# A change to a kernel

A Trainium2 kernel in raw Bass. Each change is traced through the code before it is run; then its result is given, and at the end why.

## The inputs

From the reference program:

~~~python
D_MODEL = 1024
BATCH = 1
SEQ = 512
DEPTH = 2
N_MEM = 256
XA_HEADS = 4
XA_HD = D_MODEL // XA_HEADS
W_A = D_MODEL
H_A = 8
HD_A = W_A // H_A
CONV_A = 4
C_RG = 8.0
W_B = D_MODEL // 2
POOL_WINDOWS = (2, 4, 8, 16)
G_B = len(POOL_WINDOWS)
HD_B = W_B // G_B
IN_AB = 2 * W_A + W_B
OUT_AB = W_A + W_B
CONV_C = 31
D_FF = 3 * D_MODEL
CONV_F = 3
EPS = 1e-6
N_EVEN = (DEPTH + 1) // 2
N_ODD = DEPTH // 2
DEPTH_2 = 1
GRID_W = 64
HEAD_DIM = 64
RWKV_HEADS = 8
RWKV_WIDTH = RWKV_HEADS * HEAD_DIM
DECAY_RANK = 64
ICLR_RANK = 64
GATE_RANK = 128
NA_HEADS = 8
NA_WIDTH = NA_HEADS * HEAD_DIM
NA_MAX_WIN_ROWS = 8
NA_WIN_COLS = 16
N_GROUPS = 4
EXPERTS_PER_GROUP = 8
N_EXPERTS = N_GROUPS * EXPERTS_PER_GROUP
D_EXPERT = 256
TOP_K_IN_GROUP = 2
RMS_EPS = 1e-6
GN_EPS = 64e-5
NEG_INF = -1e30
RWKV_COLS = 3 * RWKV_WIDTH + 2 * DECAY_RANK + 2 * ICLR_RANK + GATE_RANK
NA_COLS = 3 * NA_WIDTH
GATE_COLS = 2 * D_MODEL
IN_COLS = RWKV_COLS + NA_COLS + GATE_COLS
def setup_inputs(seed=0):
    out = dict(first_inputs(seed))
    for name, value in second_inputs(seed + 1).items():
        if name != "x":
            out[name + "_2"] = value
    return out
def setup_inputs(seed=0):
    import zlib
    import numpy as np
    out = dict(_drawn_inputs(seed))
    spreads = {}
    factors = {'a_gate_x_b': 4.694,
     'a_gate_a_b': 8.0,
     'c_b_pw1': 3.386,
     'c_ln_b': 3.149,
     'xa_norm': 4.07,
     'xa_mem_norm': 2.908,
     'lnx_g_2': 2.937,
     'lnx_b_2': 6.447,
     'q_gain_2': 8.0,
     'k_gain_2': 8.0,
     'rpb_2': 7.654,
     'b_gate_2': 8.0,
     'b_router_group_2': 46.943,
     'b_router_expert_2': 3.135}
    for name, (base, spread) in spreads.items():
        noise = np.random.default_rng([zlib.crc32(name.encode()), seed]).standard_normal(out[name].shape)
        drawn = base * np.exp(spread * noise) if base else spread * noise
        out[name] = __import__('jax').numpy.asarray(drawn.astype(out[name].dtype))
    for name, factor in factors.items():
        out[name] = (out[name] * factor).astype(out[name].dtype)
    return out
~~~

## The kernel

This version passes the check below. Parts that the changes do not touch are left out, as marked.

~~~python
import itertools
import math
from contextlib import ExitStack
import numpy as np
import concourse.bass as bass
from concourse import mybir
F32 = mybir.dt.float32
F32R = mybir.dt.float32r
U8 = mybir.dt.uint8
U32 = mybir.dt.uint32
ALU = mybir.AluOpType
ACT = mybir.ActivationFunctionType
AX_X = mybir.AxisListType.X
P = 128
D = 1024
S = 512
KT = D // P
# ... lines 18 to 20 left out
XA_HD = D // XA_HEADS
D_FF = 3 * D
# ... lines 23 to 28 left out
HEAD = 64
# ... lines 30 to 32 left out
N_EXPERTS = N_GROUPS * PER_GROUP
D_EXPERT = 256
CHUNK = 64
SPARE = 2 * S // P - 1
BLOCKS = N_EXPERTS + SPARE
WIDE, ROWS_AHEAD = 4, 3
# ... lines 39 to 58 left out
def _columns():
    at, n = {}, 0
    for key, _, _ in _vector_names():
        at[key] = n
        n += _WIDTH.get(key, 1024) // P
    for key, taps, width in (("a_conv_w", CONV_A, D), ("c_dw_w", CONV_C, D),
                             ("f_dw_w0", CONV_F, D_FF), ("f_dw_w1", CONV_F, D_FF)):
        at[key] = n
        n += taps * width // P
    for key in ("q_gain", "k_gain"):
        at[key] = n
# ... lines 70 to 96 left out
def _consts():
# ... lines 98 to 100 left out
    for g, w in enumerate(POOL_WINDOWS):
# ... lines 102 to 117 left out
def _expert_consts():
    p = np.arange(P)
    c = {"before_less_one": (p[:, None] < p[None, :]) - 1.0, "one32": np.ones((P, 32)),
# ... lines 121 to 125 left out
         "place": np.broadcast_to(np.arange(P), (P, P)), "block_id": np.broadcast_to(np.arange(BLOCKS), (P, BLOCKS)),
# ... lines 127 to 132 left out
        half = 1 << l
# ... lines 134 to 137 left out
    at, n = {}, 0
    for k, v in arrays.items():
        at[k] = (n, v.shape[1])
# ... lines 141 to 146 left out
    def mark(self, *event):
        self.count += self.step
        assert self.value.get(event, self.count) == self.count, event
        self.value[event] = self.count
        return self.sem, self.step
    def at(self, *event):
        return self.sem, (self.value.get(event, self.step) if Line.counting else self.value[event])
    def now(self):
        return self.sem, self.count
# ... lines 156 to 161 left out
    def then_inc(self, *args):
        return self
    def wait_ge(self, *args):
        return self
def build(nc, stream, vectors, consts, rconsts, x_in, mem_in, gates_w, group_w, lora_w,
# ... lines 167 to 169 left out
    def line(name, step=1):
        lines.append(Line(stack.enter_context(nc.semaphore(name)), step))
        return lines[-1]
    def dma_line(name):
        return line(name, 16)
# ... lines 175 to 200 left out
    place = {what: n for n, what in enumerate(plan)}
# ... lines 202 to 328 left out
    with ExitStack() as ph:
        e_rcol = sb(ph, "e_rstd_col", [P, 4])
        e_rb = sb(ph, "e_router_b", [P, 36])
        ec_at, n_ec = _places(_expert_consts())
        e_c = sb(ph, "e_constants", [P, n_ec])
        e_wide = sb(ph, "e_w_raw", [P, WIDE, UNIT])
        e_h_row = sb(ph, "e_h_row", [P, ROWS_AHEAD, D])
        with ExitStack() as under:
            e_place = sb(under, "e_at_place", [P, 8, P])
        e_h_hi, e_h_lo = sb(ph, "e_h_hi", [P, 2, KT, P], F32R), sb(ph, "e_h_lo", [P, 2, KT, P], F32R)
        e_y_row = sb(ph, "e_y_row", [P, 2, D])
        e_he = sb(ph, "e_he", [P, 2, D_EXPERT])
        e_he_hi, e_he_lo = sb(ph, "e_he_hi", [P, 2, 2, P], F32R), sb(ph, "e_he_lo", [P, 2, 2, P], F32R)
        e_small = sb(ph, "e_routing", [P, 1424])
        e_index = sb(ph, "e_index", [P, 8 + BLOCKS + 3 * SPARE], U32)
    second_half.close()
    def ring(n):
        return ring1 if n < mixers_at else ring2
    def unit(n, cols):
        return [ring(n)[part][n % SLOTS][:, :].rearrange("p (k c) -> p k c", c=cols) for part in ("hi", "lo")]
    vec_load, const_load = dma_line("vectors_load"), dma_line("consts_load")
    x_load = [dma_line(f"x_load{i}") for i in range(4)]
    raw_load = [dma_line(f"w_raw{i}_load") for i in range(RAW)]
    w_hi, w_lo = line("w_hi_rounded"), line("w_lo_left")
    pe_norm, act_norm, dve_norm = line("pe_norm_sums"), line("act_norm"), line("dve_norm")
    pool_norm = line("pool_square_sums")
    pe_ab, act_ab, dve_ab = line("pe_ab"), line("act_ab"), line("dve_ab")
    gw_load = [dma_line(f"ab_gate_w{i}") for i in range(2)]
    group_load = dma_line("ab_group_w_load")
    pe_xa, act_xa, dve_xa, pool_xa = line("pe_xa"), line("act_xa"), line("dve_xa"), line("pool_xa")
    mem_load = [dma_line(f"xa_mem_load{i}") for i in range(2)]
    pe_f, act_f, dve_f = line("pe_ffn"), line("act_ffn"), line("dve_ffn")
    pe_c, act_c, dve_c = line("pe_conformer"), line("act_conformer"), line("dve_conformer")
    dve_final = line("dve_final_norm")
    x_spilled = [dma_line(f"x_spill_store{i}") for i in range(2)]
    p_store = [dma_line(f"p_store{i}") for i in range(STAGES)]
    pe_p, act_p, dve_p = line("pe_second"), line("act_second"), line("dve_second")
    rw_const_load = dma_line("rw_loads")
    rkv_load = [[dma_line(f"rw_load{i}{m}") for m in range(3)] for i in range(3)]
    ya_store, yb_store = dma_line("ya_store"), dma_line("yb_store")
    pe_kk, act_kk, dve_kk = line("pe_kk"), line("act_kk"), line("dve_kk")
    pe_rw = [line(f"pe_rwkv{d}") for d in range(2)]
    act_rw = [line(f"act_rwkv{d}") for d in range(2)]
    dve_rw = [line(f"dve_rwkv{d}") for d in range(2)]
    pool_rw = [line(f"pool_rwkv{d}") for d in range(2)]
    pe_tail, act_tail, dve_tail = line("pe_tail"), line("act_tail"), line("dve_tail")
    pe_na, act_na, dve_na = line("pe_na"), line("act_na"), line("dve_na")
    na_v_load = [dma_line(f"na_v_load{i}") for i in range(2)]
    na_qk_load = [dma_line(f"na_qk_load{c}") for c in range(2)]
    na_bias_load = [dma_line(f"na_bias{a}") for a in range(2)]
    pe_mix, act_mix, dve_mix = line("pe_mix"), line("act_mix"), line("dve_mix")
    x_reload = dma_line("x_reload")
    y_reload = [dma_line(f"y_reload{i}") for i in range(2)]
    gate_reload = [dma_line(f"gate_reload{i}") for i in range(4)]
    pe_e, act_e, dve_e = line("pe_experts"), line("act_experts"), line("dve_experts")
    e_const_load = dma_line("e_loads")
    RAWS = RAW + WIDE
    e_raw_load = [dma_line(f"e_raw_load{i}") for i in range(RAWS)]
    e_spare_load = [dma_line(f"e_spare_load{i}") for i in range(RAWS)]
    e_hi, e_lo = line("e_hi_rounded"), line("e_lo_left")
# ... lines 389 to 395 stand in the diff
        b = bank_turn[0] % 7
        assert bank_of.get(name, b) == b, name
        bank_turn[0] += 1
        if bank_freed[b]:
            T.wait_ge(*bank_freed[b][0].at(*bank_freed[b][1]))
        bank_freed[b] = (freed_by, event)
        bank_of[name] = b
        return bank[b]
    def held(*name):
        return bank[bank_of[name]]
    unit_end = {}
    def new_splits(n):
        first = 0 if n < mixers_at else mixers_at
        limit = mixers_at if n < mixers_at else n_units
        if n == first:
            return range(n, n + 2) if n else range(0)
        if n == mixers_at + 1:
            return range(n + 1, n + 3)
        return range(n + SLOTS - 1, min(n + SLOTS, limit))
    def sp_load_unit(Y, n):
        Y.dma_start(ring(n)["raw"][n % RAW][:, :], stream[n]).then_inc(*raw_load[n % RAW].mark(n))
    def sp_take(Y, n):
        for m in (list(range(SLOTS)) if n == 0 else []) + list(new_splits(n)):
            if m + RAW < (mixers_at if n < mixers_at else n_units):
                Y.wait_ge(*w_lo.at(m))
                sp_load_unit(Y, m + RAW)
    def act_split(A, m):
        A.wait_ge(*raw_load[m % RAW].at(m))
        if m >= SLOTS and m - SLOTS in unit_end:
            A.wait_ge(*unit_end[m - SLOTS][0].at(*unit_end[m - SLOTS][1]))
        A.activation(ring(m)["hi"][m % SLOTS][:, :], ring(m)["raw"][m % RAW][:, :], ACT.Copy).then_inc(*w_hi.mark(m))
    def dve_split(V, m):
        V.wait_ge(*w_hi.at(m))
        V.tensor_tensor(ring(m)["lo"][m % SLOTS][:, :], ring(m)["raw"][m % RAW][:, :],
                        ring(m)["hi"][m % SLOTS][:, :].bitcast(F32), ALU.subtract).then_inc(*w_lo.mark(m))
    def act_take(A, n):
        for m in new_splits(n):
            act_split(A, m)
    def dve_take(V, n):
        for m in new_splits(n):
            dve_split(V, m)
    def matmul(T, out_ap, lhsT, rhs, first=True, last=True):
        return T.matmul(out_ap, lhsT, rhs, start=first, stop=last, skip_group_check=True)
    def split_matmul(T, out_ap, l_hi, l_lo, r_hi, r_lo, first, last):
        matmul(T, out_ap, l_hi, r_hi, first, False)
        matmul(T, out_ap, l_hi, r_lo, False, False)
        return matmul(T, out_ap, l_lo, r_hi, False, last)
    def project(T, n, cols, c, acts, tiles, b, done, event, ready=None, width=S, rest=None):
        hi, lo = unit(n, cols)
        T.wait_ge(*w_lo.at(n))
        for i, k in enumerate(tiles):
            if rest and k not in rest:
                continue
            if ready:
                T.wait_ge(*ready(k))
            mm = split_matmul(T, b[:, 0:width], hi[:, i, c * P:(c + 1) * P], lo[:, i, c * P:(c + 1) * P],
                              acts[0][:, k, :], acts[1][:, k, :], i == 0, i == len(tiles) - 1)
        mm.then_inc(*done.mark(*event))
        unit_end[n] = (done, event)
    def stt(V, out_ap, in0, scalar, in1, op0, op1):
        return V.scalar_tensor_tensor(out=out_ap, in0=in0, scalar=scalar, in1=in1, op0=op0, op1=op1)
    def ts(V, out_ap, a, s1, s2, op0, op1=None):
# ... lines 458 to 490 left out
    def dve_norm_tile(V, i, j, x_ready):
        V.wait_ge(*x_ready)
        if i == 6:
            V.wait_ge(*act_norm.at(7, "hi", j))
            stt(V, xg_of(7)[1][:, j, :], x[:, j, :], both_gains[:, j:j + 1], xg_of(7)[0][:, j, :].bitcast(F32),
                ALU.mult, ALU.subtract).then_inc(*dve_norm.mark(7, "lo", j))
        elif NORMS[i] is not None:
            V.wait_ge(*act_norm.at(i, "hi", j))
            stt(V, xg_of(i)[1][:, j, :], x[:, j, :], vcol(NORMS[i], j), xg_of(i)[0][:, j, :].bitcast(F32),
# ... lines 500 to 530 left out
    def act_norm_root(A, i):
        A.wait_ge(*pe_norm.at(i, "sum"))
        A.activation(root[:, :], bank[7][:, :], ACT.Sqrt, scale=1.0 / D, bias=const("eps")).then_inc(
# ... lines 534 to 539 left out
    def pe_out(T, units, cols, acts, tiles, done, tag, i=None, ready=None, opened=None, after=None):
        for u, n in enumerate(units):
            for c in range(cols // P):
                j = u * cols // P + c
# ... lines 544 to 547 left out
                project(T, n, cols, c, acts, tiles, b, done, (*tag, j), ready if j == 0 else None, rest=rest)
# ... lines 549 to 552 left out
    def act_out(A, units, cols, added, tag, i, xg_free, square_free, beside=None, after=None, taken=0):
        for u, n in enumerate(units):
# ... lines 555 to 558 left out
            for c in range(cols // P):
                j = u * cols // P + c
# ... lines 561 to 565 left out
    def dve_out(V, units, cols, done, added, tag, i=None, bias=None, beside=None, after=None, taken=0):
        for u, n in enumerate(units):
# ... lines 568 to 571 left out
            for c in range(cols // P):
                j = u * cols // P + c
# ... lines 574 to 576 left out
                else:
                    stt(V, x[:, j, :], held(*tag, j)[:, :], vcol(bias, j), x[:, j, :], ALU.add, ALU.add).then_inc(
# ... lines 579 to 633 left out
    def sp_mixer(Y):
# ... lines 635 to 645 left out
        for u, n in enumerate(units_of("ab_out_a", 4)):
            sp_xa_mem(Y, 0, u)
            sp_take(Y, n)
    def pe_mixer(T):
# ... lines 650 to 669 left out
        def open_out():
            for j in range(ab_open):
# ... lines 672 to 674 left out
                cols = slice((j % 2) * P, (j % 2 + 1) * P)
                b = take_bank(T, ("xa", j), dve_ab, "xa", j)
                for k in range(4):
                    T.wait_ge(*dve_ab.at("y_lo", k))
                    split_matmul(T, b[:, :], hi[:, k, cols], lo[:, k, cols], ab_y_hi[:, k, :], ab_y_lo[:, k, :],
# ... lines 680 to 784 left out
    def dve_decay(V):
# ... lines 786 to 808 left out
        stt(V, decay_e, decay_e, 2.0, decay_n, ALU.mult, ALU.add).then_inc(*dve_ab.mark("d7"))
# ... lines 810 to 812 left out
    def dve_mixer(V):
        def head(h):
# ... lines 815 to 820 left out
            for k in range(CONV_A - 1):
# ... lines 822 to 824 left out
                stt(V, ab_xr[:, i, s:], ab_zr[:, i, 0:S - s], ab_tap(h)(k), ab_xr[:, i, s:], ALU.mult,
# ... lines 826 to 839 left out
        def pool(g):
# ... lines 841 to 853 left out
            stt(V, src, src, 1.0 / POOL_WINDOWS[g], u, ALU.mult, ALU.subtract).then_inc(*dve_ab.mark("mean", g))
# ... lines 855 to 866 left out
        def multipliers(mine):
            for h in mine:
# ... lines 869 to 873 left out
                stt(V, ab_mult[h], ab_tmp[2][:, :], 1.0, ab_mult[h], ALU.add, ALU.mult).then_inc(
# ... lines 875 to 970 left out
    def dve_xa_mem(V, l, u):
        m = xa[l]
        for k in (2 * u, 2 * u + 1):
            V.wait_ge(*act_xa.at(l, "m_hi", k))
            stt(V, m["m_lo"][:, k, :], xa_mem[:, k % 2, :], vcol(f"xa_mem_norm{l}", k),
# ... lines 976 to 1007 left out
    def act_xa_begin(A, l):
        act_take(A, place[(f"wk{l}", 0)])
        A.wait_ge(*pe_xa.at(l, "mem_sum"))
        A.activation(xa_m_rstd[:, :], held(l, "mem_sum")[:, 0:N_MEM], ACT.Sqrt, scale=1.0 / D,
# ... lines 1012 to 1017 left out
    def xa_units(l):
        return [n for n, (name, _) in enumerate(plan) if name in (f"wk{l}", f"wq{l}", f"wv{l}", f"wo{l}")]
# ... lines 1020 to 1022 left out
    def pe_xa_stage(T, l):
# ... lines 1024 to 1029 left out
        def values(u):
# ... lines 1031 to 1033 left out
            for t in range(2):
                b = take_bank(T, (l, "v", u, t), dve_xa, l, "v", u, t)
                rows = slice(t * P, (t + 1) * P)
                for k in range(KT):
                    mm = split_matmul(T, b[:, 0:2 * P], m["m_hi"][:, k, rows], m["m_lo"][:, k, rows],
# ... lines 1039 to 1220 left out
    def dve_ffn(V, l):
# ... lines 1222 to 1226 left out
        for p in range(3):
            for j in range(KT):
# ... lines 1229 to 1234 left out
                for k in range(CONV_F - 1):
# ... lines 1236 to 1238 left out
                    stt(V, m["g"][:, s, sh:], m["z"][:, s, 0:S - sh], f_tap(l, ch)(k), m["g"][:, s, sh:], ALU.mult,
# ... lines 1240 to 1256 left out
    def sp_conformer(Y):
        for n in units_of("pw1", KT):
            sp_take(Y, n)
        for u, n in enumerate(units_of("pw2", 4)):
            sp_xa_mem(Y, 1, u)
            sp_take(Y, n)
    def pe_conformer(T):
# ... lines 1264 to 1271 left out
        for j in range(KT):
# ... lines 1273 to 1276 left out
            for m, k in enumerate(c_order):
# ... lines 1278 to 1282 left out
                moved = slice(C_PAD - odd, C_PAD + S - sh)
# ... lines 1284 to 1298 left out
    def act_conformer(A):
        n_diag = 0
        taps = slice(col["c_dw_w"], col["c_dw_w"] + KT * CONV_C)
# ... lines 1302 to 1331 left out
        A.activation(c_mu[:, :], held("c_mean")[:, :], ACT.Copy, scale=1.0 / D).then_inc(*act_c.mark("mean"))
# ... lines 1333 to 1338 left out
        A.activation(c_mu[:, :], held("c_var")[:, :], ACT.Sqrt, scale=1.0 / D, bias=const("eps")).then_inc(
# ... lines 1340 to 1347 left out
    def dve_conformer(V):
        V.wait_ge(*normed(3))
        n_last = -1
        taps = slice(col["c_dw_w"], col["c_dw_w"] + KT * CONV_C)
# ... lines 1352 to 1364 left out
        for j in range(KT):
# ... lines 1366 to 1369 left out
            stt(V, c_t1[:, i, :], c_t1[:, i, :], vcol("c_b1", j), c_t2[:, i, :], ALU.add, ALU.mult).then_inc(
                *dve_c.mark("glu", j))
            V.wait_ge(*act_c.at("last_tap", j))
            for k in range(CONV_C_PE, CONV_C - 1):
                s = CONV_C - 1 - k
                V.wait_ge(*dve_c.now())
                stt(V, c_h[:, j, s:], c_t1[:, i, 0:S - s], c_tap(j)(k), c_h[:, j, s:], ALU.mult, ALU.add).then_inc(
# ... lines 1377 to 1394 left out
        for j in range(KT + 1):
            if j < KT:
                stt(V, c_h[:, j, :], c_h[:, j, :], vcol("c_ln_g", j), c_t1[:, 0, :], ALU.mult, ALU.mult).then_inc(
# ... lines 1398 to 1410 left out
    def act_final(A):
        A.wait_ge(*act_norm.at(6, "root"))
        A.activation(square[:, 0, :], root[:, :], ACT.Square, scale=float(np.sqrt(D * EPS))).then_inc(
            *act_norm.mark(7, "eps"))
        A.wait_ge(*dve_final.at("sum"))
        A.activation(square[:, 1, :], square[:, 0, :], ACT.Sqrt, scale=1.0 / D).then_inc(*act_norm.mark(7, "root"))
    def dve_final_norm(V):
# ... lines 1418 to 1423 left out
        for j in range(KT):
# ... lines 1425 to 1427 left out
            stt(V, x[:, j, :], x[:, j, :], vcol("final", j), root[:, :], ALU.mult, ALU.mult).then_inc(
# ... lines 1429 to 1438 left out
    def sp_second(Y):
# ... lines 1440 to 1459 left out
        for u, n in enumerate(units_of("na_v", 2)):
# ... lines 1461 to 1463 left out
        for u, n in enumerate(units_of("na_qk", 4) + units_of("gate_a", 4) + units_of("gate_b", 4)):
# ... lines 1465 to 1470 left out
    def pe_second(T, first):
        for s, (name, u, c, _) in enumerate(p_shifts):
# ... lines 1473 to 1480 left out
        for u in range(2):
# ... lines 1482 to 1484 left out
            for t in range(4):
                rows = slice(t * P, (t + 1) * P)
                b = take_bank(T, ("nav", u, t), dve_p, "out", P_V + 4 * u + t)
                for k in range(KT):
                    mm = split_matmul(T, b[:, 0:2 * P], ring1["xg"][0][:, k, rows], ring1["xg"][1][:, k, rows],
# ... lines 1490 to 1496 left out
        for i, (t, c) in enumerate(qk_tiles):
# ... lines 1498 to 1512 left out
    def act_second(A, first):
        A.wait_ge(*x_spilled[0].at("x"))
        for s, (name, u, c, mu) in enumerate(p_shifts):
# ... lines 1516 to 1534 left out
        for k, (t, c) in enumerate(qk_tiles):
# ... lines 1536 to 1555 left out
    def dve_second(V, first):
# ... lines 1557 to 1563 left out
        for s, (name, u, c, mu) in enumerate(p_shifts):
# ... lines 1565 to 1572 left out
            stt(V, dst[:, 1:], z[:, 0:S - 1], vcol("mu_prev", mu), dst[:, 1:], ALU.mult, ALU.add).then_inc(
                *dve_p.mark("previous", s))
            V.wait_ge(*dve_p.now())
            stt(V, dst[:, 0:S - 1], z[:, 1:], vcol("mu_next", mu), dst[:, 0:S - 1], ALU.mult, ALU.add).then_inc(
# ... lines 1577 to 1588 left out
        def qk_out(t, c):
# ... lines 1590 to 1594 left out
            stt(V, dst, dst, p_gain8[:, :] if c == 0 else vcol("k_gain"), square[:, c, :], ALU.mult,
                ALU.mult).then_inc(*dve_p.mark("out", i))
        for k, (t, c) in enumerate(qk_tiles):
# ... lines 1598 to 1656 left out
    def half_rows(e):
        return slice(e * CHUNK, (e + 1) * CHUNK)
# ... lines 1659 to 1662 left out
    def fours(q):
        return slice(4 * q, 4 * q + 4)
# ... lines 1665 to 1768 left out
    def pe_parts(T):
# ... lines 1770 to 1781 left out
        def direction(t, d):
# ... lines 1783 to 1788 left out
            for m, (name, low) in enumerate((("lw", wl), ("a", al))):
# ... lines 1790 to 1798 left out
            def products(name, lhs, rhs, freed_by, freed):
                for q in range(2):
                    b = take_bank(T, (name, t, d, q), freed_by, freed, t, q)
                    for i in range(4):
                        for e in range(2):
                            rows, c = half_rows(q ^ e), half_rows(2 * i + e)
                            mm = matmul(T, b[half_rows(e), i * HEAD:(i + 1) * HEAD], lhs[rows, c], rhs[rows, c])
# ... lines 1806 to 1868 left out
            for par in range(2):
                hc = slice(par * HEAD, (par + 1) * HEAD)
                for c in range(8):
                    i, rows, b = c // 2, slice((c % 2) * HEAD, (c % 2 + 1) * HEAD), b_eo[c % 2]
                    o, o2 = slice(i * HEAD, (i + 1) * HEAD), slice((4 + i) * HEAD, (5 + i) * HEAD)
                    matmul(T, b[hc, o], UW[rows, par, i, HEAD:P], tokB[rows, i, hc])
                    matmul(T, b[hc, o2], tokB[rows, i, hc], UW[rows, par, i, 0:HEAD], True, False)
                    mm = matmul(T, b[hc, o2], tokK[rows, i, hc], rw_tokV[rows, i, hc], False, True)
# ... lines 1877 to 1900 left out
            for step in range(7):
# ... lines 1902 to 1905 left out
                for par in range(2):
                    hc = slice(par * HEAD, (par + 1) * HEAD)
# ... lines 1908 to 1913 left out
            for c in range(8):
                for par in range(2):
                    hc = slice(par * HEAD, (par + 1) * HEAD)
                    o = slice(c * CHUNK, (c + 1) * CHUNK)
# ... lines 1918 to 2112 left out
    def dve_parts(V):
# ... lines 2114 to 2124 left out
        def direction(t, d):
# ... lines 2126 to 2149 left out
            V.tensor_tensor(t3, t2, t0, ALU.subtract).then_inc(*done.mark("before", t))
# ... lines 2151 to 2166 left out
            stt(V, A_, A_, -1.0, kk, ALU.mult, ALU.mult).then_inc(*done.mark("A", t))
# ... lines 2168 to 2229 left out
                V.tensor_tensor(St[:, c_next, :], held("S", t, d, step)[:, 0:HEAD], N_[:, c, :], ALU.add).then_inc(
                    *done.mark("S", t, step))
            yield
        def tail(t):
# ... lines 2234 to 2236 left out
            stt(V, ksum, ksum, vcol("r_k", t), r_, ALU.mult, ALU.mult).then_inc(*dve_tail.mark("rk", t))
# ... lines 2238 to 2241 left out
            stt(V, yt, held("tail_sum", t)[:, :], -1.0 / HEAD, yt, ALU.mult, ALU.add).then_inc(
# ... lines 2243 to 2257 left out
            stt(V, yt, yt, vcol("lnx_g", t), ksum, ALU.mult, ALU.add).then_inc(*dve_tail.mark("scaled", t))
# ... lines 2259 to 2263 left out
        def attention():
            for u in range(8):
                yield
                for i in na_order:
                    st = na_stat[:, i, 0:4]
                    at = 2 - 2 * (i % 2)
                    rows = na_bias[:, i // 2, at:at + 8, :].rearrange("p m k -> p (m k)")
# ... lines 2271 to 2275 left out
                    V.tensor_tensor(na_score[:, i, :], held("na_s", u, i)[:, :], rows, ALU.add).then_inc(
# ... lines 2277 to 2332 left out
    def sp_combine(Y):
        for side, name in enumerate(("o_rwkv", "o_na")):
# ... lines 2335 to 2345 left out
    def pe_combine(T):
        for side, name in enumerate(("o_rwkv", "o_na")):
# ... lines 2348 to 2355 left out
    def act_combine(A):
        for side, name in enumerate(("o_rwkv", "o_na")):
# ... lines 2358 to 2374 left out
    def dve_combine(V):
        for side, name in enumerate(("o_rwkv", "o_na")):
# ... lines 2377 to 2405 left out
    for k in range(BLOCKS + 1):
        if k < BLOCKS:
# ... lines 2408 to 2410 left out
    e_raws = [z[:, :] for z in ring2["raw"]] + [e_wide[:, i, :] for i in range(WIDE)]
# ... lines 2412 to 2422 left out
    r_w1, r_w2 = piece(4, 1), piece(4, 1)
# ... lines 2424 to 2430 left out
    r_of_block = e_spread[:, 512:512 + 8 * BLOCKS].rearrange("p (i b) -> p i b", i=8)
    r_at_place = e_place[:, :, :]
    r_count, r_blocks, r_ended, r_begun = piece(32), piece(32), piece(32), piece(32)
    r_slot_f, r_owner = piece(8), piece(SPARE)
    e_slot, e_table = e_index[:, 0:8], e_index[:, 8:8 + BLOCKS]
    e_w_index = e_index[:, 8 + BLOCKS:8 + BLOCKS + 3 * SPARE].rearrange("p (b u) -> p b u", u=3)
    def flat(ap):
        return ap.rearrange("p a b -> p (a b)")
    def econst(name):
        a, n = ec_at[name]
        return e_c[:, a:a + n]
    def h_tile(j):
        return e_place[:, 4 * j:4 * j + 4, :].rearrange("p a b -> p (a b)") if j < 2 else square[:, (j + 1) % 2, :]
    def row_of(t, cols):
        return (e_y_row if t < 2 else e_h_row)[:, t % 2, cols]
    def gate_at(k):
        return (3 * k - 1, 3 * k) if k else (0, 1)
    def down_at(k):
        return 3 * k + 4 if k + 1 < BLOCKS else 3 * k + 2
    def unit_splits(m):
        return range(SLOTS) if m == 0 else range(m + SLOTS - 1, min(m + SLOTS, len(e_units)))
    def loads_at(m):
        return [s + RAWS for s in unit_splits(m) if s + RAWS < len(e_units)]
    def raw_landed(m):
        return (e_raw_load if e_units[m][0] < N_EXPERTS else e_spare_load)[m % RAWS].at(m)
    def unit_read(m):
        k = e_order.index(e_units[m][0])
        return pe_e.at("down", k, 1) if e_units[m][1] == 2 else pe_e.at("gate", k, e_units[m][1])
    def e_hi_of(m):
        return ring2["hi"][(n_units + m) % SLOTS]
    def e_lo_of(m):
        return ring2["lo"][(n_units + m) % SLOTS]
    def sp_load_expert(Y, m):
        e, u = e_units[m]
        row = (3 * e + u) * P
        Y.dma_start(e_raws[m % RAWS], expert_rows[row:row + P, :]).then_inc(*e_raw_load[m % RAWS].mark(m))
    def sp_use(Y, m):
        for n in loads_at(m):
            if e_units[n][0] < N_EXPERTS:
                Y.wait_ge(*e_lo.at(n - RAWS))
                sp_load_expert(Y, n)
    def sp_experts(Y):
        Y.wait_ge(*normed(8))
        Y.dma_start(e_c[:, :], econsts).then_inc(*e_const_load.mark("constants"))
        Y.dma_start(e_rb[:, :], router_b).then_inc(*e_const_load.mark("bias"))
        Y.wait_ge(*w_lo.at(router_unit))
        for m in range(RAWS):
            sp_load_expert(Y, m)
        Y.wait_ge(*act_e.at("row", KT - 1, 3))
        for t in range(4):
            Y.dma_start(h_rows[t * P:(t + 1) * P, :], row_of(t, slice(0, D))).then_inc(*h_store.mark(t))
        y_rows_at = y_rows.rearrange("(p b) d -> p b d", b=BLOCKS)
        for k in range(BLOCKS + 1):
            if k < BLOCKS:
                for m in gate_at(k):
                    sp_use(Y, m)
            if k >= 1:
                sp_use(Y, down_at(k - 1))
                Y.wait_ge(*act_e.at("y", k - 1))
# ... lines 2490 to 2500 stand in the diff
        for t in range(4):
            mm = T.transpose(b[:, t * P:(t + 1) * P], h_tile(j)[:, t * P:(t + 1) * P], const("ident"))
        mm.then_inc(*pe_e.mark("rows", j))
    def pe_turn_rows(T, k):
        T.wait_ge(*row_load[k % ROWS_AHEAD].at(k))
        for half in range(2):
            b = take_bank(T, ("turn", k, half), dve_e, "h_lo", k, half)
            for c in range(4):
                kt = 4 * half + c
                mm = T.transpose(b[:, c * P:(c + 1) * P], e_h_row[:, k % ROWS_AHEAD, kt * P:(kt + 1) * P],
                                 const("ident"))
            mm.then_inc(*pe_e.mark("turn", k, half))
    def pe_gate_up(T, k):
        i = k % 2
        b = take_bank(T, ("e_gate", k), dve_e, "he", k)
        for half, m in enumerate(gate_at(k)):
            T.wait_ge(*e_lo.at(m))
            T.wait_ge(*dve_e.at("h_lo", k, half))
            hi, lo = [z[:, :].rearrange("p (k c) -> p k c", k=4) for z in (e_hi_of(m), e_lo_of(m))]
            for c in range(4):
                kt = 4 * half + c
                matmul(T, b[:, :], e_h_hi[:, i, kt, :], hi[:, c, :], kt == 0, False)
                matmul(T, b[:, :], e_h_hi[:, i, kt, :], lo[:, c, :], False, False)
                mm = matmul(T, b[:, :], e_h_lo[:, i, kt, :], hi[:, c, :], False, kt == KT - 1)
            mm.then_inc(*pe_e.mark("gate", k, half))
    def pe_turn_he(T, k):
        b = take_bank(T, ("turn_he", k), dve_e, "he_lo", k)
        T.wait_ge(*dve_e.at("he", k))
        for c in range(2):
            mm = T.transpose(b[:, c * P:(c + 1) * P], e_he[:, k % 2, c * P:(c + 1) * P], const("ident"))
        mm.then_inc(*pe_e.mark("turn_he", k))
    def pe_down(T, k):
        i, m = k % 2, down_at(k)
        T.wait_ge(*e_lo.at(m))
        T.wait_ge(*dve_e.at("he_lo", k))
        hi, lo = [z[:, :].rearrange("p (k c) -> p k c", k=2) for z in (e_hi_of(m), e_lo_of(m))]
        for half in range(2):
            b = take_bank(T, ("down", k, half), (act_e, dve_e)[half], "y", k)
            cols = slice(half * S, (half + 1) * S)
            for c in range(2):
                matmul(T, b[:, :], e_he_hi[:, i, c, :], hi[:, c, cols], c == 0, False)
                matmul(T, b[:, :], e_he_hi[:, i, c, :], lo[:, c, cols], False, False)
                mm = matmul(T, b[:, :], e_he_lo[:, i, c, :], hi[:, c, cols], False, c == 1)
            mm.then_inc(*pe_e.mark("down", k, half))
    def pe_experts(T):
        b = take_bank(T, ("router",), dve_e, "z")
        project(T, router_unit, 2 * P, 0, ring2["xg"], range(KT), b, pe_e, ("router",), xg_ready(8))
        for j in range(2):
            pe_rows_of_tile(T, j)
        b = take_bank(T, ("logits",), dve_e, "logits")
        T.wait_ge(*dve_e.at("z"))
        for t in range(4):
            mm = T.transpose(b[:, t * 36:(t + 1) * 36], square[0:36, 0, t * P:(t + 1) * P], const("ident")[0:36, 0:36])
        mm.then_inc(*pe_e.mark("logits"))
        b = take_bank(T, ("e_col",), dve_e, "col")
        for t in range(4):
            mm = matmul(T, b[:, t:t + 1], rstd[0:1, t * P:(t + 1) * P], const("ident")[0:1, 0:1])
        mm.then_inc(*pe_e.mark("col"))
# ... lines 2559 to 2565 left out
        matmul(T, b[:, P:P + 32], const("ones"), r_so_far[:, :, 3]).then_inc(*pe_e.mark("ranks"))
# ... lines 2567 to 2570 left out
        for i in range(8):
            mm = matmul(T, b[:, 0:BLOCKS], r_at_place[:, i, :], r_of_block[:, i, :], i == 0, i == 7)
        mm.then_inc(*pe_e.mark("table"))
        pe_turn_rows(T, 0)
        for k in range(BLOCKS + 1):
            if k < BLOCKS:
                pe_gate_up(T, k)
            if k + 1 < BLOCKS:
# ... lines 2579 to 2581 left out
            if k < BLOCKS:
                pe_turn_he(T, k)
        for t in range(4):
            for half in range(2):
                b = take_bank(T, ("x_row", t, half), dve_e, "out_w1", t, half)
                for c in range(4):
                    mm = T.transpose(b[:, c * P:(c + 1) * P], x[:, 4 * half + c, t * P:(t + 1) * P], const("ident"))
                mm.then_inc(*pe_e.mark("x_row", t, half))
    def act_h_tile(A, j):
        if j >= 4:
            A.wait_ge(*pe_e.at("rows", j - 2))
        elif j == 3:
            A.wait_ge(*pe_e.at("logits"))
        A.activation(h_tile(j), x[:, j, :], ACT.Identity, scale=vcol("norm2_g", j)).then_inc(*act_e.mark("h", j))
    def act_rows_of_tile(A, j):
        A.wait_ge(*pe_e.at("rows", j))
        A.wait_ge(*dve_e.at("col"))
        for t in range(4):
            A.activation(row_of(t, slice(j * P, (j + 1) * P)), held("rows", j)[:, t * P:(t + 1) * P], ACT.Copy,
                         scale=e_rcol[:, t:t + 1]).then_inc(*act_e.mark("row", j, t))
    def act_use(A, m):
        for n in unit_splits(m):
# ... lines 2604 to 2609 left out
            A.activation(e_hi_of(n)[:, :], e_raws[n % RAWS], ACT.Copy).then_inc(*e_hi.mark(n))
    def act_turn_rows(A, k):
        for half in range(2):
            A.wait_ge(*pe_e.at("turn", k, half))
            if k >= 2:
                A.wait_ge(*pe_e.at("gate", k - 2, 1))
            A.activation(e_h_hi[:, k % 2, 4 * half:4 * half + 4, :],
                         held("turn", k, half)[:, :].rearrange("p (k c) -> p k c", k=4), ACT.Copy).then_inc(
                *act_e.mark("h_hi", k, half))
    def act_experts(A):
# ... lines 2620 to 2627 left out
        A.activation(r_w2, r_w2, ACT.Exp).then_inc(*act_e.mark("w2_exp"))
        A.wait_ge(*h_store.at(3))
        act_turn_rows(A, 0)
        for k in range(BLOCKS + 1):
            if k < BLOCKS:
                for m in gate_at(k):
                    act_use(A, m)
                A.wait_ge(*pe_e.at("gate", k, 1))
                if k >= 2:
                    A.wait_ge(*pe_e.at("turn_he", k - 2))
                A.activation(e_he[:, k % 2, :], held("e_gate", k)[:, 0:D_EXPERT], ACT.Silu).then_inc(
                    *act_e.mark("silu", k))
            if k + 1 < BLOCKS:
                act_turn_rows(A, k + 1)
            if k >= 1:
                act_use(A, down_at(k - 1))
                A.wait_ge(*pe_e.at("down", k - 1, 0))
                if k >= 3:
                    A.wait_ge(*y_store[(k - 1) % 2].at(k - 3))
                A.activation(e_y_row[:, (k - 1) % 2, 0:S], held("down", k - 1, 0)[:, :], ACT.Copy).then_inc(
                    *act_e.mark("y", k - 1))
            if k < BLOCKS:
                A.wait_ge(*pe_e.at("turn_he", k))
# ... lines 2651 to 2667 left out
    def dve_choose(V):
        V.wait_ge(*normed(8))
        V.wait_ge(*pe_e.at("router"))
        V.wait_ge(*e_const_load.at("bias"))
        V.tensor_tensor(square[:, 0, :], held("router")[:, :], rstd[:, :], ALU.mult).then_inc(*dve_e.mark("z"))
        V.wait_ge(*pe_e.at("logits"))
        V.tensor_tensor(r_logits, held("logits")[:, 0:4 * 36].rearrange("p (t c) -> p t c", t=4),
                        e_rb[:, :].unsqueeze(1).to_broadcast([P, 4, 36]), ALU.add).then_inc(*dve_e.mark("logits"))
        V.wait_ge(*pe_e.at("col"))
# ... lines 2677 to 2693 left out
        stt(V, r_e8, r_one1, -3e38, r_e8, ALU.mult, ALU.add).then_inc(*dve_e.mark("e8_rest"))
# ... lines 2695 to 2698 left out
        V.tensor_tensor(r_w2, r_v2, r_v1, ALU.subtract).then_inc(*dve_e.mark("v_less"))
        for c, one in enumerate((r_one1, r_one2)):
# ... lines 2701 to 2708 left out
    def dve_weights(V):
        V.wait_ge(*act_e.at("w2_exp"))
        V.tensor_reduce(r_p_group, r_g_tmp, AX_X, ALU.add).then_inc(*dve_e.mark("g_sum"))
        ts(V, r_w1, r_w2, 1.0, None, ALU.add).then_inc(*dve_e.mark("w_sum"))
# ... lines 2713 to 2715 left out
        V.reciprocal(r_w1, r_w1).then_inc(*dve_e.mark("w_inv"))
        V.wait_ge(*dve_e.now())
        V.tensor_tensor(r_w1, r_w1, r_p_group, ALU.mult).then_inc(*dve_e.mark("w1"))
        V.wait_ge(*dve_e.now())
        V.tensor_tensor(r_w2, r_w2, r_w1, ALU.mult).then_inc(*dve_e.mark("w2"))
    def dve_place_rows(V):
        count = held("ranks")[:, P:P + 32]
        rank = held("ranks")[:, 0:P].rearrange("p (e t) -> p t e", t=4)
        V.wait_ge(*pe_e.at("ranks"))
        ts(V, r_beyond, rank, float(P), None, ALU.is_ge).then_inc(*dve_e.mark("beyond"))
        ts(V, r_blocks, count, float(P + 1), None, ALU.is_ge).then_inc(*dve_e.mark("blocks", 1))
        for m in range(2, 4):
            V.wait_ge(*dve_e.at("beyond" if m == 2 else "quot2"))
            stt(V, r_quot, rank, float(m * P), r_beyond if m == 2 else r_quot, ALU.is_ge, ALU.add).then_inc(
                *dve_e.mark(f"quot{m}"))
            V.wait_ge(*dve_e.at("blocks", m - 1))
            stt(V, r_blocks, count, float(m * P + 1), r_blocks, ALU.is_ge, ALU.add).then_inc(
                *dve_e.mark("blocks", m))
        V.wait_ge(*dve_e.at("quot3"))
        stt(V, r_rank, r_quot, -float(P), rank, ALU.mult, ALU.add).then_inc(*dve_e.mark("rank_in_block"))
# ... lines 2736 to 2766 left out
        V.tensor_tensor(r_of_block, r_block_of.unsqueeze(2).to_broadcast([P, 8, BLOCKS]),
                        econst("block_id").unsqueeze(1).to_broadcast([P, 8, BLOCKS]), ALU.is_equal).then_inc(
            *dve_e.mark("is_block"))
        V.wait_ge(*dve_e.now())
        for c in range(2):
            half = r_of_block[:, 4 * c:4 * c + 4, :]
            V.tensor_tensor(half, half, econst("token").unsqueeze(2).to_broadcast([P, 4, BLOCKS]), ALU.mult).then_inc(
                *dve_e.mark("of_block") if c else dve_e.mark("of_block_0"))
        stt(V, r_slot_f, r_rank_of, float(BLOCKS), r_block_of, ALU.mult, ALU.add).then_inc(*dve_e.mark("slot_f"))
        V.wait_ge(*dve_e.now())
        V.tensor_copy(e_slot, r_slot_f).then_inc(*dve_e.mark("slot"))
        owners = r_over[0][:, 0:SPARE * 32].rearrange("p (b e) -> p b e", b=SPARE)
        V.tensor_tensor(owners, econst("block").unsqueeze(2).to_broadcast([P, SPARE, 32]),
                        r_ended.unsqueeze(1).to_broadcast([P, SPARE, 32]), ALU.is_ge).then_inc(*dve_e.mark("owners"))
        V.wait_ge(*dve_e.now())
        V.tensor_reduce(r_owner, owners, AX_X, ALU.add).then_inc(*dve_e.mark("owner"))
        V.wait_ge(*dve_e.now())
        ts(V, r_owner, r_owner, 3.0 * P, None, ALU.mult).then_inc(*dve_e.mark("owner_row"))
        V.wait_ge(*dve_e.now())
        for u in range(3):
            V.tensor_tensor(e_w_index[:, :, u], r_owner, econst("row")[:, u:u + 1].to_broadcast([P, SPARE]),
                            ALU.add).then_inc(*dve_e.mark("w_index", u))
        V.wait_ge(*pe_e.at("table"))
        V.tensor_copy(e_table, held("table")[:, 0:BLOCKS]).then_inc(*dve_e.mark("table"))
    def dve_use(V, m):
        for n in unit_splits(m):
            V.wait_ge(*e_hi.at(n))
            V.tensor_tensor(e_lo_of(n)[:, :], e_raws[n % RAWS], e_hi_of(n)[:, :].bitcast(F32), ALU.subtract).then_inc(
                *e_lo.mark(n))
    def dve_turn_rows(V, k):
        for half in range(2):
            dst = slice(4 * half, 4 * half + 4)
            V.wait_ge(*act_e.at("h_hi", k, half))
            V.tensor_tensor(e_h_lo[:, k % 2, dst, :], held("turn", k, half)[:, :].rearrange("p (k c) -> p k c", k=4),
                            e_h_hi[:, k % 2, dst, :].bitcast(F32), ALU.subtract).then_inc(*dve_e.mark("h_lo", k, half))
    def dve_experts(V):
        dve_choose(V)
        dve_place_rows(V)
        dve_weights(V)
        V.wait_ge(*h_store.at(3))
        dve_turn_rows(V, 0)
        for k in range(BLOCKS + 1):
            if k < BLOCKS:
                for m in gate_at(k):
                    dve_use(V, m)
                V.wait_ge(*act_e.at("silu", k))
                V.tensor_tensor(e_he[:, k % 2, :], e_he[:, k % 2, :], held("e_gate", k)[:, D_EXPERT:],
                                ALU.mult).then_inc(*dve_e.mark("he", k))
            if k + 1 < BLOCKS:
                dve_turn_rows(V, k + 1)
            if k >= 1:
                dve_use(V, down_at(k - 1))
                V.wait_ge(*pe_e.at("down", k - 1, 1))
                if k >= 3:
                    V.wait_ge(*y_store[(k - 1) % 2].at(k - 3))
                V.tensor_copy(e_y_row[:, (k - 1) % 2, S:], held("down", k - 1, 1)[:, :]).then_inc(
                    *dve_e.mark("y", k - 1))
            if k < BLOCKS:
                V.wait_ge(*act_e.at("he_hi", k))
# ... lines 2826 to 2843 stand in the diff
            return G.indirect_dma_start(dst, None, src, at_rows)
        return G.indirect_dma_start(dst, None, src, at_rows, bounds_check=limit, oob_is_err=False)
    def pool_load_rows(G, k):
        if k >= ROWS_AHEAD:
            G.wait_ge(*pe_e.at("turn", k - ROWS_AHEAD, 1))
        pool_gather(G, e_h_row[:, k % ROWS_AHEAD, :], h_rows, e_table[:, e_order[k]:e_order[k] + 1]).then_inc(
            *row_load[k % ROWS_AHEAD].mark(k))
    def pool_use(G, m):
        for n in loads_at(m):
            e, u = e_units[n]
            if e >= N_EXPERTS:
                G.wait_ge(*e_lo.at(n - RAWS))
                pool_gather(G, e_raws[n % RAWS], expert_rows, e_w_index[:, e - N_EXPERTS, u:u + 1],
                            3 * P * N_EXPERTS - 1).then_inc(*e_spare_load[n % RAWS].mark(n))
    def pool_experts(G):
        G.wait_ge(*normed(8))
        G.wait_ge(*h_store.at(3))
        G.wait_ge(*dve_e.at("table"))
        for k in range(ROWS_AHEAD):
            pool_load_rows(G, k)
        if ROWS_AHEAD < BLOCKS:
            pool_load_rows(G, ROWS_AHEAD)
        for k in range(BLOCKS + 1):
            if k < BLOCKS:
                for m in gate_at(k):
                    pool_use(G, m)
            if k + 1 + ROWS_AHEAD < BLOCKS:
                pool_load_rows(G, k + 1 + ROWS_AHEAD)
            if k >= 1:
                pool_use(G, down_at(k - 1))
        for k in (BLOCKS - 2, BLOCKS - 1):
            G.wait_ge(*y_store[k % 2].at(k))
        G.wait_ge(*e_lo.at(len(e_units) - 1))
# ... lines 2877 to 2883 stand in the diff
        pe_ffn(T, 0)
        pe_conformer(T)
        pe_xa_stage(T, 1)
        pe_ffn(T, 1)
        pe_final(T)
        quarter, tail, attention = pe_parts(T)
        first = quarter(0)
        pe_second(T, first)
        side_by_side(quarter, tail, attention, first)
        pe_combine(T)
        pe_experts(T)
    def scalar_program(A):
        act_decay(A)
        act_start(A)
        act_mixer(A)
        act_xa_stage(A, 0)
        act_ffn(A, 0)
        act_conformer(A)
        act_xa_stage(A, 1)
        act_ffn(A, 1)
        act_final(A)
        quarter, tail, attention = act_parts(A)
        first = quarter(0)
        act_second(A, first)
        side_by_side(quarter, tail, attention, first)
        act_combine(A)
        act_experts(A)
    def vector_program(V):
        dve_decay(V)
        dve_start(V)
        dve_mixer(V)
        dve_xa_stage(V, 0)
        dve_ffn(V, 0)
        dve_conformer(V)
        dve_xa_stage(V, 1)
        dve_ffn(V, 1)
        dve_final_norm(V)
        quarter, tail, attention = dve_parts(V)
        first = quarter(0)
        dve_second(V, first)
        side_by_side(quarter, tail, attention, first)
        dve_combine(V)
        dve_experts(V)
    def gpsimd_program(G):
        pool_norm_sums(G, 0)
        pool_norm_sums(G, 1, lambda G, u: pool_xa_mem(G, 0, u))
        for i in range(2, 4):
            pool_norm_sums(G, i)
        pool_norm_sums(G, 4, lambda G, u: pool_xa_mem(G, 1, u))
        for i in range(5, 7):
            pool_norm_sums(G, i)
        quarter, tail, attention = pool_parts(G)
        first = quarter(0)
        G.wait_ge(*rw_const_load.at("up"))
        for step in range(PREP_STEPS):
            advance(first)
# ... lines 2940 to 2968 left out
def _unit_arrays(inp):
    def pack(w, cols):
        k, n = w.shape
        return w.reshape(k // P, P, n // cols, cols).transpose(2, 1, 0, 3).reshape(n // cols, P, -1)
# ... lines 2973 to 2977 left out
    w["ab_in"] = pack(pairs(w_in[:, 0:D], w_in[:, D:2 * D]), 2 * P)
    w["pool_in"] = pack(w_in[:, 2 * D:], 2 * P)
    w["ab_out_a"] = pack(inp["ab_w_out"][0][0:D], 2 * P)
    w["ab_out_b"] = pack(inp["ab_w_out"][0][D:], 4 * P)
    w["pw1"] = pack(pairs(inp["c_w_pw1"][0][:, 0:D], inp["c_w_pw1"][0][:, D:]), 2 * P)
    w["pw2"] = pack(inp["c_w_pw2"][0], 2 * P)
    for l in range(DEPTH):
# ... lines 2985 to 2988 left out
        w[f"down{l}"] = np.concatenate([pack(inp["f_w_down"][l][p * D:(p + 1) * D], 2 * P) for p in range(3)])
# ... lines 2990 to 2992 left out
    zero = np.zeros((D, P), np.float32)
# ... lines 2994 to 3001 left out
    w["gate_a"], w["gate_b"] = pack(gates[:, 0:D], 2 * P), pack(gates[:, D:], 2 * P)
    w["o_rwkv"], w["o_na"] = pack(inp["w_o_rwkv_2"][0], 4 * P), pack(inp["w_o_na_2"][0], 4 * P)
    w["w_out2"] = pack(inp["w_out_2"][0], 2 * P)
    router = np.concatenate([inp["w_router_group_2"][0], inp["w_router_expert_2"][0],
                             np.zeros((D, 2 * P - 36), np.float32)], axis=1)
    w["router"] = pack(router, 2 * P)
    return np.stack([w[name][i] for name, i in _plan()])
def _expert_rows(inp):
    gate_up = np.concatenate([inp["w_gate_e_2"][0], inp["w_up_e_2"][0]], axis=2)
    gate_up = gate_up.reshape(N_EXPERTS, 2, 4, P, S).transpose(0, 1, 3, 2, 4).reshape(N_EXPERTS, 2, P, UNIT)
    down = inp["w_down_e_2"][0].reshape(N_EXPERTS, 1, 2, P, D).transpose(0, 1, 3, 2, 4).reshape(N_EXPERTS, 1, P, UNIT)
# ... lines 3013 to 3016 left out
def kernel(**inputs):
# ... lines 3018 to 3020 left out
    cols = []
    for _, name, layer in _vector_names():
        a = inp[name] if layer is None else inp[name][layer]
        cols.append(a.reshape(-1, P).T)
    for name, layer in (("a_conv_w", 0), ("c_dw_w", 0), ("f_dw_w", 0), ("f_dw_w", 1)):
        a = inp[name][layer]
        taps, width = a.shape
        cols.append(a.reshape(taps, width // P, P).transpose(2, 1, 0).reshape(P, -1))
    for name in ("q_gain_2", "k_gain_2"):
        cols.append(np.tile(inp[name][0], 2).reshape(P, 1))
# ... lines 3031 to 3035 left out
    arrays = {
        "stream": _unit_arrays(inp),
        "vectors": np.concatenate(cols, axis=1),
# ... lines 3039 to 3056 left out
    out = nc.dram_tensor("out", (S, D), F32, kind="ExternalOutput").ap()
# ... lines 3058 to 3060 left out
    h_rows = nc.dram_tensor("h_rows", (S, D), F32, kind="Internal").ap()
    y_rows = nc.dram_tensor("y_rows", (P * BLOCKS, D), F32, kind="Internal").ap()
# ... lines 3063 to 3065 left out
~~~

## The check

Each version is built for the chip and then run in the instruction-level simulator with its race detector on. The run must end, and the outputs must be finite and agree with the reference within bounds. A version can fail by a data race, a semaphore race, a deadlock, NaN or inf, wrong values, a read of memory that it has not written, or a refusal by the build. The simulator fills memory that was never written with NaN and refuses most reads of bytes that still belong to an earlier tile.

## Change 1, to the kernel above

~~~diff
--- before.py
+++ after.py
@@ -389,7 +389,7 @@
     h_store = dma_line("h_rows_store")
     row_load = [dma_line(f"e_row_load{i}") for i in range(ROWS_AHEAD)]
     y_store = [dma_line(f"e_y_store{i}") for i in range(2)]
-    gather_dma = [dma_line(f"e_gather{t}") for t in range(4)]
+    gather_dma = [[dma_line(f"e_gather{t}{c}") for c in range(2)] for t in range(4)]
     out_store = [dma_line(f"out_store{i}") for i in range(2)]
     bank_turn, bank_of, bank_freed = [0], {}, [None] * 7
     def take_bank(T, name, freed_by, *event):
@@ -2490,11 +2490,15 @@
                 Y.wait_ge(*dve_e.at("y", k - 1))
                 Y.dma_start(y_rows_at[:, e_order[k - 1], :], e_y_row[:, (k - 1) % 2, :]).then_inc(
                     *y_store[(k - 1) % 2].mark(k - 1))
-        for t in range(4):
+        for t in range(3):
             Y.wait_ge(*dve_e.at("out", t, 1))
-            Y.dma_start(out[t * P:(t + 1) * P, :], e_y_row[:, t % 2, :]).then_inc(*out_store[t % 2].mark(t))
+            Y.dma_start(out[t * P:(t + 1) * P, :], row_of(t, slice(0, D))).then_inc(*out_store[0].mark(t))
+        for half in range(2):
+            cols = slice(half * S, (half + 1) * S)
+            Y.wait_ge(*dve_e.at("out", 3, half))
+            Y.dma_start(out[3 * P:4 * P, cols], row_of(3, cols)).then_inc(*out_store[1].mark(3, half))
         Y.wait_ge(*out_store[0].at(2))
-        Y.wait_ge(*out_store[1].at(3))
+        Y.wait_ge(*out_store[1].at(3, 1))
     def pe_rows_of_tile(T, j):
         T.wait_ge(*act_e.at("h", j))
         b = take_bank(T, ("rows", j), act_e, "row", j, 3)
@@ -2826,18 +2830,22 @@
                 V.tensor_tensor(e_he_lo[:, k % 2, :, :],
                                 held("turn_he", k)[:, 0:2 * P].rearrange("p (k c) -> p k c", k=2),
                                 e_he_hi[:, k % 2, :, :].bitcast(F32), ALU.subtract).then_inc(*dve_e.mark("he_lo", k))
+        halves = [slice(half * S, (half + 1) * S) for half in range(2)]
         for t in range(4):
-            for half in range(2):
-                cols = slice(half * S, (half + 1) * S)
+            V.wait_ge(*gather_dma[t][0].at("rows"))
+            if t < 2:
+                V.wait_ge(*y_store[t].at(BLOCKS - 1 - (BLOCKS - 1 - t) % 2))
+            else:
+                V.wait_ge(*pe_e.at("turn", BLOCKS - 1, 1))
+            for half, cols in enumerate(halves):
                 V.wait_ge(*pe_e.at("x_row", t, half))
-                V.wait_ge(*gather_dma[t].at(1))
-                if half == 0:
-                    V.wait_ge(*(out_store[t % 2].at(t - 2) if t >= 2 else y_store[t % 2].at(BLOCKS - 1 - t)))
-                stt(V, e_y_row[:, t % 2, cols], e_raws[t][:, cols], r_w1[:, t, :], held("x_row", t, half)[:, :],
+                stt(V, row_of(t, cols), e_raws[t][:, cols], r_w1[:, t, :], held("x_row", t, half)[:, :],
                     ALU.mult, ALU.add).then_inc(*dve_e.mark("out_w1", t, half))
-                V.wait_ge(*dve_e.now())
-                stt(V, e_y_row[:, t % 2, cols], e_raws[t][:, D + half * S:D + (half + 1) * S], r_w2[:, t, :],
-                    e_y_row[:, t % 2, cols], ALU.mult, ALU.add).then_inc(*dve_e.mark("out", t, half))
+            V.wait_ge(*gather_dma[t][1].at("rows"))
+            for half, cols in enumerate(halves):
+                V.wait_ge(*dve_e.at("out_w1", t, half))
+                stt(V, row_of(t, cols), e_raws[t][:, D + half * S:D + (half + 1) * S], r_w2[:, t, :],
+                    row_of(t, cols), ALU.mult, ALU.add).then_inc(*dve_e.mark("out", t, half))
     def pool_gather(G, dst, src, index, limit=None):
         at_rows = bass.IndirectOffsetOnAxis(ap=index, axis=0)
         if limit is None:
@@ -2877,7 +2885,7 @@
         for t in range(4):
             for c in range(2):
                 pool_gather(G, e_raws[t][:, c * D:(c + 1) * D], y_rows, e_slot[:, 4 * c + t:4 * c + t + 1]).then_inc(
-                    *gather_dma[t].mark(c))
+                    *gather_dma[t][c].mark("rows"))
     def tensor_program(T):
         pe_mixer(T)
         pe_xa_stage(T, 0)
~~~

### Trace

1. The diff, hunk by hunk.
 - `gather_dma` goes from 4 semaphores to a 4 by 2 nested list (`e_gather{t}{c}`).
 - SP tail: t = 0, 1, 2 are stored from `row_of(t, slice(0, D))` on `out_store[0]`. Tile 3 is stored as two column halves on `out_store[1]`, and the last waits are `at(2)` and `at(3, 1)`.
 - Vector tail: a `halves` list; per tile one gather wait, then a `y_store` or PE "turn" wait, two `out_w1` instructions, the second gather wait, and two `out` instructions. The target becomes `row_of(t, cols)`.
 - `pool_experts`: the gathers increment `gather_dma[t][c].mark("rows")`.

2. Semaphore supply. Four are added. Summing the printed lines, with 8 gather semaphores, gives about 103, plus `STAGES`, plus `RAW`, plus twice `RAW + 4`. `RAW` and `STAGES` are not printed, but these are small ring depths. The Trainium skill's kernel overview gives 256 semaphores per core, of which some are reserved. With single-digit depths the total stays near 140, so four more fit.

3. Gather semaphores. Pool runs t = 0..3, c = 0..1 and marks `("rows",)` once on each line, so each has value 16. Vector waits `gather_dma[t][0].at("rows")` = 16 before reading `e_raws[t][:, cols]`, with cols 0:512 and 512:1024, exactly the c = 0 bytes `c * D:(c + 1) * D`. It waits `[t][1]` = 16 before reading `D + half * S:D + (half + 1) * S`, that is 1024:1536 and 1536:2048, the c = 1 bytes. Could 16 be met by another DMA's increments? Each semaphore now has a single DMA. The skill's DMA page states that the full 16 means all data landed and that one semaphore per in-flight transfer is the safe form. The early wait for c = 0 would be unsafe on the old shared semaphore, and the split is what makes it valid.

4. Numbers for the block waits. `SPARE` = 2*512/128 - 1 = 7. `BLOCKS` = 32 + 7 = 39, taking `N_EXPERTS` = 4 * 8 from the inputs. The last block is 38. For t = 0: 38 - (38 % 2) = 38, on `y_store[0]`. For t = 1: 38 - (37 % 2) = 37, on `y_store[1]`. Both parities match the semaphore that SP marks, `y_store[(k - 1) % 2].mark(k - 1)`. Each is the last event on its line, so all stores out of `e_y_row` slot t have landed before `out_w1` overwrites it. The Scalar writes of slot 0 precede the store through `Y.wait_ge(*act_e.at("y", k - 1))`. No key is missing.

5. The new target `e_h_row` for t = 2 and 3: slots 0 and 1 of three. Who still touches them? The Pool row loads fill slot k % 3: k = 36 goes to slot 0, k = 37 to slot 1, k = 38 to slot 2. Is any load later than k = 38? `pool_load_rows` is called for k = 0..2, for 3, and for `k + 1 + ROWS_AHEAD < BLOCKS`, so the last is 38. Readers are the transposes in `pe_turn_rows`, which wait `row_load[k % ROWS_AHEAD].at(k)` first. Vector waits `pe_e.at("turn", 38, 1)`. The skill's tensor page says matmuls start and complete in program order, and transposes are matmuls, so turns 36 and 37 are finished and their loads had landed.

6. Older accesses to `e_h_row`. `act_rows_of_tile` wrote it and SP stored it to `h_rows`. Vector waits `h_store.at(3)` = 64 before `dve_turn_rows(V, 0)`, which is the full total of four DMAs. Nothing older remains. The buffer is allocated directly on `ph`; `e_place`, under `under`, is the one whose space is given back to `e_h_hi`, and it is not used as a row target here.

7. Vector ordering inside a tile. For t = 0 the marks are `out_w1(0,0)`, `out_w1(0,1)`, `out(0,0)`, `out(0,1)`. Does `out(0,0)` read stale results, since the wait on `dve_e.now()` is gone? It is replaced by `V.wait_ge(*dve_e.at("out_w1", t, half))`, which names the exact producer of the columns it reads. For half 1 the same wait names `out_w1(0,1)`. Tile 3 runs the same way. The skill's Vector page warns that the pipeline drain alone does not make a read-after-write safe; the named semaphore does. `r_w1` and `r_w2` are older than these values: Vector's later waits on its own chain through PE and Scalar, all above "w2", cover both.

8. PSUM banks. `take_bank(T, ("x_row", t, half), dve_e, "out_w1", t, half)` takes 8 banks of a ring of 7. The eighth, (3, 1), reuses the bank of (0, 0) and waits `out_w1(0,0)`. Vector needs only `x_row(0,0)`, the gather and `y_store` for that, so no cycle forms. Reading of the bank happens only in `out_w1`, and PE writes it under `x_row`, waited per half. The event name is still marked, at a count that `Line.value` records. Moving `out_w1(t,1)` ahead of `out(t,0)` frees banks earlier and needs `x_row(t,1)` earlier. PE issues that without depending on `out(t,0)`.

9. Cross-engine cycle. Pool's final gathers wait on `y_store` 37 and 38 and the last `e_lo`, all before the tail. Vector's `turn` 38 wait concerns work that its own `dve_turn_rows(V, 38)` already depended on through Scalar. It closes at once.

10. SP tail, tiles 0 to 2. SP waits `dve_e.at("out", t, 1)`, the last mark of the tile, then reads `row_of(t, 0:1024)`. Is that source overwritten while the DMA runs? The four targets are four distinct slots: `e_y_row` 0 and 1, `e_h_row` 0 and 1. This makes the removed wait `out_store[t % 2].at(t - 2)` unnecessary. Three DMAs share `out_store[0]`: values 16, 32, 48. Only 48 is waited, which needs every increment, so no partial mix can satisfy it.

11. SP tail, tile 3. `at("out", 3, 0)` is followed by a read of columns 0:512 of slot 1. Vector may still be writing 512:1024 in `out(3,1)`; the bytes are disjoint. Then `at("out", 3, 1)` precedes the store of 512:1024. Destinations are `out[384:512, 0:512]` and `[384:512, 512:1024]`, disjoint and complete. Marks are 16 and 32; the wait is on 32, the total.

12. Operands. Each `stt` is [128, 512] fp32, with one PSUM input at most and SBUF operands starting at partition 0. Slices of `e_h_row[:, 1, 512:1024]` stay within the row of 1024. The arithmetic is unchanged: `w1 * y1 + x`, then plus `w2 * y2`.

13. Weighing. No fault remains. The riskiest new access is the Vector write into `e_h_row` for t = 2 and 3, closed by `V.wait_ge(*pe_e.at("turn", BLOCKS - 1, 1))` together with `T.wait_ge(*row_load[k % ROWS_AHEAD].at(k))`. The next is the early read of the first gather, closed by its own semaphore. The forecast is that the version passes.

Verdict before the run: it passes the check (chance of passing: 95 in 100).

### Result

The version passed the check. It also gave the right result on a Trainium2 chip.

## Why change 1 passed

A near version failed with a semaphore race:

~~~text
SemaphoreRace: DVE (I-25512) waits for semaphore $213 e_gather0 >= 16, which can be met by Pool (I-26086) (incremented it to 16) and also by Pool (I-26089) (incremented it to 32): on hardware the wait may pass after either.
~~~

From that version to this one:

~~~diff
--- before.py
+++ after.py
@@ -390,5 +390,5 @@
     row_load = [dma_line(f"e_row_load{i}") for i in range(ROWS_AHEAD)]
     y_store = [dma_line(f"e_y_store{i}") for i in range(2)]
-    gather_dma = [dma_line(f"e_gather{t}") for t in range(4)]
+    gather_dma = [[dma_line(f"e_gather{t}{c}") for c in range(2)] for t in range(4)]
     out_store = [dma_line(f"out_store{i}") for i in range(2)]
     bank_turn, bank_of, bank_freed = [0], {}, [None] * 7
@@ -2833,5 +2833,5 @@
         halves = [slice(half * S, (half + 1) * S) for half in range(2)]
         for t in range(4):
-            V.wait_ge(*gather_dma[t].at(0))
+            V.wait_ge(*gather_dma[t][0].at("rows"))
             if t < 2:
                 V.wait_ge(*y_store[t].at(BLOCKS - 1 - (BLOCKS - 1 - t) % 2))
@@ -2842,5 +2842,5 @@
                 stt(V, row_of(t, cols), e_raws[t][:, cols], r_w1[:, t, :], held("x_row", t, half)[:, :],
                     ALU.mult, ALU.add).then_inc(*dve_e.mark("out_w1", t, half))
-            V.wait_ge(*gather_dma[t].at(1))
+            V.wait_ge(*gather_dma[t][1].at("rows"))
             for half, cols in enumerate(halves):
                 V.wait_ge(*dve_e.at("out_w1", t, half))
@@ -2886,5 +2886,5 @@
             for c in range(2):
                 pool_gather(G, e_raws[t][:, c * D:(c + 1) * D], y_rows, e_slot[:, 4 * c + t:4 * c + t + 1]).then_inc(
-                    *gather_dma[t].mark(c))
+                    *gather_dma[t][c].mark("rows"))
     def tensor_program(T):
         pe_mixer(T)
~~~

It could most easily have broken at the Vector engine's early use of the first gather. The old kernel waited `gather_dma[t].at(1)`, the full 32 of two gathers, before any read. The change starts `out_w1` once c = 0 has landed, while c = 1 may be in flight.

The near version did this on one semaphore per tile. Its wait `gather_dma[t].at(0)` is the message's `e_gather0 >= 16`. Pool I-26086 is likely c = 0 and I-26089 likely c = 1 of tile 0. Each DMA adds 16 as up to 16 engines finish, so increments from both can make up 16 while part of `e_raws[t][:, cols]` is unwritten.

`gather_dma = [[dma_line(f"e_gather{t}{c}") for c in range(2)] for t in range(4)]` gives each gather its own line. `gather_dma[t][0].at("rows")` is then 16, its whole total, and `gather_dma[t][1].at("rows")` guards the second half of the row.

The deciding rule is in both the message and the Trainium skill's DMA page: two DMAs that can be in flight together must not share a semaphore on which the total of one of them alone is waited. The near version's effect on a chip is not run; this version gave the right result there.

The trace in hindsight. Step 3 decided it: two gathers, one semaphore each, 16 waited for each, and it named the old shared semaphore as unsafe for an early wait, which the near run confirms. Recounted: the printed semaphores give 103 besides the `STAGES` and `RAW` rings; the last blocks are 38 and 37; `e_h_row` slots 0 and 1 last held k = 36 and 37; the eighth `x_row` bank reuses the first. Step 2's "near 140" rests on unprinted `RAW` and `STAGES`, a guess; the build's acceptance settles that the semaphores fit. The result also leaves no reported fault in the reuse of `e_h_row` or in tile 3's half stores.

To carry over. When a wait for several DMAs on one semaphore is split so that a consumer starts after the first, check that the first DMA has its own semaphore, or that the later one's increments are ordered after the wait or after the first one's increments.
